# A change to a kernel

A Trainium2 kernel in Tile for eight cores. Each change is traced through the code before it is run; then its result is given, and at the end why.

## The inputs

From the reference program:

~~~python
D_MODEL = 1024
BATCH = 1
SEQ = 1024
DEPTH = 1
HEAD_DIM = 64
A_HEADS = 4
A_VDIM = 2 * HEAD_DIM
B_HEADS = 8
B_KV_HEADS = 2
B_WINDOW = 128
C_HEADS = 8
C_KV_HEADS = 2
CMP_BLOCK = 32
CMP_STRIDE = 16
CMP_HIDDEN = 256
SEL_BLOCK = 64
N_SELECT = 16
C_WINDOW = 512
MIX_WIDTH = B_HEADS * HEAD_DIM
N_BRANCH = 3
D_FF = 4 * D_MODEL
NUM_BUCKETS = 32
MAX_DISTANCE = 128
TOTAL_HEADS = A_HEADS + B_HEADS + C_HEADS
Q_BLOCK = 128
SEL_Q_BLOCK = 64
NEG_INF = -1e30
FORCE_BONUS = 1e4
EPS = 1e-6
SPLIT_SIZES = (
    A_HEADS * 2 * HEAD_DIM,
    A_HEADS * 2 * HEAD_DIM,
    A_HEADS * A_VDIM,
    B_HEADS * HEAD_DIM,
    B_KV_HEADS * HEAD_DIM,
    B_KV_HEADS * HEAD_DIM,
    C_HEADS * HEAD_DIM,
    6 * C_KV_HEADS * HEAD_DIM,
    C_HEADS * 3,
    N_BRANCH * D_MODEL,
)
IN_COLS = sum(SPLIT_SIZES)
kernel_name = 'hybrid_gated_diffattn_swa_nsa'
_drawn_inputs = setup_float32
def setup_float32(seed: int = 0) -> dict:
    key = jax.random.key(0)
    ks = jax.random.split(key, 17)
    def nrm(k, shape, scale):
        return jax.random.normal(k, shape, jnp.float32) * scale
    return {
        'x': nrm(ks[0], (BATCH, SEQ, D_MODEL), 1.0),
        'w_in': nrm(ks[1], (DEPTH, D_MODEL, IN_COLS), D_MODEL ** -0.5),
        'qk_gain': 1.0 + nrm(ks[2], (DEPTH, 8, HEAD_DIM), 0.1),
        'diff_lambda': nrm(ks[3], (DEPTH, 4, HEAD_DIM), 0.1),
        'diff_subln': 1.0 + nrm(ks[4], (DEPTH, A_VDIM), 0.1),
        'sinks': nrm(ks[5], (DEPTH, B_HEADS), 0.5),
        'cmp_pos': nrm(ks[6], (DEPTH, 2, CMP_BLOCK, HEAD_DIM), 0.5),
        'cmp_w1': nrm(ks[7], (DEPTH, 2, CMP_BLOCK * HEAD_DIM, CMP_HIDDEN), (CMP_BLOCK * HEAD_DIM) ** -0.5),
        'cmp_w2': nrm(ks[8], (DEPTH, 2, CMP_HIDDEN, HEAD_DIM), CMP_HIDDEN ** -0.5),
        'w_branch': nrm(ks[9], (DEPTH, N_BRANCH, MIX_WIDTH, D_MODEL), MIX_WIDTH ** -0.5),
        'w_out': nrm(ks[10], (DEPTH, D_MODEL, D_MODEL), D_MODEL ** -0.5),
        'norm_mix': 1.0 + nrm(ks[11], (DEPTH, D_MODEL), 0.1),
        'norm_mlp': 1.0 + nrm(ks[12], (DEPTH, D_MODEL), 0.1),
        'w_up': nrm(ks[13], (DEPTH, D_MODEL, D_FF), D_MODEL ** -0.5),
        'w_down': nrm(ks[14], (DEPTH, D_FF, D_MODEL), D_FF ** -0.5),
        'rel_bias': nrm(ks[15], (NUM_BUCKETS, TOTAL_HEADS), 0.5),
    }
def setup_float32(seed=0):
    import zlib
    import numpy as np
    out = dict(_drawn_inputs(seed))
    spreads = {}
    factors = {'diff_lambda': 8.0, 'sinks': 8.0}
    for name, (base, spread) in spreads.items():
        noise = np.random.default_rng([zlib.crc32(name.encode()), seed]).standard_normal(out[name].shape)
        drawn = base * np.exp(spread * noise) if base else spread * noise
        out[name] = __import__('jax').numpy.asarray(drawn.astype(out[name].dtype))
    for name, factor in factors.items():
        out[name] = (out[name] * factor).astype(out[name].dtype)
    return out
def setup_inputs():
    return {k: jnp.asarray(v).astype(jnp.bfloat16) for k, v in setup_float32(0).items()}
~~~

## The kernel

This version passes the check below. Parts that the changes do not touch are left out, as marked.

~~~python
import contextlib
import math
import ml_dtypes
import numpy as np
import concourse.bass as bass
import concourse.tile as tile
from concourse import mybir
BF = mybir.dt.bfloat16
F32 = mybir.dt.float32
ALU = mybir.AluOpType
ACT = mybir.ActivationFunctionType
AX = mybir.AxisListType
GROUPS = [list(range(8))]
NEG = -1e30
EPS = 1e-6
LAM_INIT = 0.8 - 0.6 * math.exp(0.0)
VOFF = 640
F1 = 640 + 328
VA, VB, VS, VW, VG = VOFF, VOFF + 129, VOFF + 194, VOFF + 259, VOFF + 324
SAFE = 60.0
def input_shard_spec():
    return {"x": (None, ("core_a", "core_b", "hbm"), None)}
def _bucket(n):
    n = np.maximum(n, 0)
    nf = np.maximum(n, 1).astype(np.float32)
    large = 16 + (np.log(nf / np.float32(16)) / np.float32(math.log(8.0)) * 16).astype(np.int32)
    return np.where(n < 16, n, np.minimum(large, 31))
def _constants():
    c = np.zeros((128, 1536), np.float32)
    c[:, 0:128] = np.eye(128)
    c[:, 128:256] = np.eye(128)[::-1]
    r = np.arange(128)[:, None]
    k = np.arange(128)[None, :]
    c[:, 256:384] = np.where(r >= k, NEG, 0.0)
    u = np.arange(119)[None, :] - 56
    c[:, 384:503] = np.where(16 * u <= r - 31, 0.0, NEG)
    c[:, 503] = (np.arange(128) >= 31).astype(np.float32)
    t = np.arange(1024)[None, :]
    c[:, 512:1536] = np.where(16 * r + 31 <= t, 0.0, NEG)
    return c
def _onehot():
    dist = np.arange(384) - 127
    b = _bucket(dist)
    out = np.zeros((33, 2, 384), np.float32)
    for j in range(383):
        for s in range(2):
            if not (dist[j] >= 0 and (s == 0 or dist[j] < 128)):
                out[32, s, j] = 1.0
                continue
            out[b[j], s, j] += 1.0
            if s == 0:
                out[31, s, j] -= 1.0
    return out.reshape(33, 768)
def _bc(ap, shape):
    return ap.broadcast_to(list(shape))
def kernel(tc, ins, outs):
    nc = tc.nc
    out = outs[0]
    pid = nc.gpsimd.partition_id()
    x = ins["x"][0]
    w_in = ins["w_in"][0].rearrange("(k p) c -> p k c", p=128)
    cdram = nc.inline_tensor(_constants().astype(ml_dtypes.bfloat16), name="consts")
    odram = nc.inline_tensor(_onehot().astype(ml_dtypes.bfloat16), name="onehot")
    gdram = nc.dram_tensor("gband", [40, 384], BF)
    es = contextlib.ExitStack()
    with es:
        cp = es.enter_context(tc.sbuf_pool(name="const", bufs=1))
        wp = es.enter_context(tc.sbuf_pool(name="weights", bufs=8))
        big = es.enter_context(tc.sbuf_pool(name="big", bufs=1))
        wk = es.enter_context(tc.sbuf_pool(name="work", bufs=2))
        sm = es.enter_context(tc.sbuf_pool(name="small", bufs=4))
        ps_s = es.enter_context(tc.psum_pool(name="ps_s", bufs=3))
        ps_o = es.enter_context(tc.psum_pool(name="ps_o", bufs=2))
        def S():
            return ps_s.tile([128, 1024], F32, name="s", tag="s")
        def T():
            return ps_s.tile([128, 1024], BF, name="t", tag="s")
        def O():
            return ps_o.tile([128, 512], F32, name="o")
        xt = big.tile([128, 1024], BF, name="xt")
        nc.sync.dma_start(out=xt[:], in_=x)
        def wload(src, n=512):
            t = wp.tile([128, 8, 512], BF, name="w")
            if src.shape[1] == 4:
                nc.sync.dma_start(out=t[:].rearrange("p (k a) c -> p k (a c)", a=2), in_=src)
            else:
                nc.sync.dma_start(out=t[:, :, 0:n], in_=src)
            return t
        gld = nc.gpsimd.dma_start
        cst = cp.tile([128, 1536], BF, name="cst")
        gmix = cp.tile([128, 1024], BF, name="gmix")
        gld(out=gmix[:], in_=ins["norm_mix"][0:1, :].broadcast_to([128, 1024]))
        gld(out=cst[:], in_=cdram[:, :])
        gains = cp.tile([128, 8, 64], BF, name="gains")
        gld(out=gains[:], in_=ins["qk_gain"][0:1].broadcast_to([128, 8, 64]))
        ident = cst[:, 0:128]
        anti = cst[:, 128:256]
        qkv_cols = [(0, 512), (512, 512), (1024, 512), (1536, 512), (2048, 256), (2304, 512), (2816, 512), (3328, 280)]
        wq = [wload(w_in[:, :, c0:c0 + n], n) for c0, n in qkv_cols]
        ohm = cp.tile([33, 768], BF, name="ohm")
        gld(out=ohm[:], in_=odram[:, :])
        rb = cp.tile([33, 20], BF, name="rb")
        nc.vector.memset(rb[:], NEG)
        gld(out=rb[0:32, :], in_=ins["rel_bias"][:, :])
        prm = cp.tile([1, 648], BF, name="prm")
        gld(out=prm[:, 0:640], in_=ins["rel_bias"][:, :].rearrange("a b -> (a b)").unsqueeze(0))
        gld(out=prm[:, 640:648], in_=ins["sinks"][0:1, :])
        cpos = cp.tile([32, 2, 64], BF, name="cpos")
        gld(out=cpos[:], in_=ins["cmp_pos"][0].rearrange("a b c -> b a c"))
        cw2 = cp.tile([128, 2, 2, 64], BF, name="cw2")
        gld(out=cw2[:], in_=ins["cmp_w2"][0].rearrange("a (k p) d -> p a k d", p=128))
        dlam = cp.tile([128, 4, 64], BF, name="dlam")
        gld(out=dlam[:], in_=ins["diff_lambda"][0:1].broadcast_to([128, 4, 64]))
        subln = cp.tile([128, 128], BF, name="subln")
        gld(out=subln[:], in_=ins["diff_subln"][0:1].broadcast_to([128, 128]))
        gmlp = cp.tile([128, 1024], BF, name="gmlp")
        gld(out=gmlp[:], in_=ins["norm_mlp"][0:1].broadcast_to([128, 1024]))
        sink = cp.tile([128, 1], BF, name="sink")
        nc.gpsimd.dma_start(out=sink[:], in_=ins["sinks"][0:1, bass.ds(pid, 1)].broadcast_to([128, 1]))
        wm = [wload(w_in[:, :, 3608 + 512 * i:3608 + 512 * (i + 1)]) for i in range(2)]
        cw1 = []
        for hv in range(2):
            t = big.tile([128, 16, 256], BF, name=f"cw1{hv}", tag=f"e{hv}")
            for a in range(2):
                nc.sync.dma_start(out=t[a * 64:(a + 1) * 64], in_=ins["cmp_w1"][0, a, hv * 1024:(hv + 1) * 1024].rearrange("(j d) h -> d j h", d=64))
            cw1.append(t)
        wm += [wload(w_in[:, :, 3608 + 512 * i:3608 + 512 * (i + 1)]) for i in range(2, 6)]
        def rstd_of(ss, n, d, tag):
            ms = sm.tile([128, n], F32, name="ms" + tag)
            nc.vector.tensor_scalar(out=ms[:], in0=ss, scalar1=1.0 / d, scalar2=EPS, op0=ALU.mult, op1=ALU.add)
            sd = sm.tile([128, n], F32, name="sd" + tag)
            nc.scalar.activation(sd[:], ms[:], ACT.Sqrt)
            rs = sm.tile([128, n], F32, name="rs" + tag)
            nc.vector.reciprocal(rs[:], sd[:])
            return rs
        def rms_T(src, g, tag):
            junk = wk.tile([128, 1024], BF, name="junk", tag="h")
            ss = sm.tile([128, 1], F32, name="ss")
            nc.scalar.activation(junk[:], src, ACT.Square, accum_out=ss[:])
            rs = rstd_of(ss[:], 1, 1024, "x")
            h = wk.tile([128, 1024], BF, name="h", tag="h")
            nc.vector.scalar_tensor_tensor(out=h[:], in0=src, scalar=rs[:], in1=g, op0=ALU.mult, op1=ALU.mult)
            pt = T()
            for k in range(8):
                nc.tensor.transpose(pt[:, k * 128:(k + 1) * 128], h[:, k * 128:(k + 1) * 128], ident)
            hT = big.tile([128, 8, 128], BF, name="hT" + tag, tag={"a": "hTa", "b": "ptc"}[tag])
            nc.vector.tensor_copy(hT[:].rearrange("p a b -> p (a b)"), pt[:])
            return hT
        hT = rms_T(xt[:], gmix[:], "a")
        band = cp.tile([20, 2, 384], BF, name="band")
        for s in range(2):
            pb = O()
            nc.tensor.matmul(pb[0:20, 0:384], rb[:], ohm[:, s * 384:(s + 1) * 384], start=True, stop=True)
            nc.vector.tensor_copy(band[:, s, :], pb[0:20, 0:384])
        gld(out=gdram[:, :].rearrange("(h s) u -> h s u", s=2), in_=band[:])
        hank = []
        for nm, row in (("hA", (pid // 2) * 2), ("hB", (pid + 4) * 2 + 1), ("hC", (pid + 12) * 2)):
            t = cp.tile([128, 256], BF, name=nm)
            g0 = gdram[bass.ds(row, 1), 0:256]
            gld(out=t[:], in_=bass.AP(g0.tensor, g0.offset, [[1, 128], [1, 256]]))
            hank.append(t)
        hA, hB, hC = hank
        gcomb = cp.tile([128, 5, 64], F32, name="gcomb")
        for i, (a, b) in enumerate(((0, 1), (2, 3), (4, 5), (4, 6), (4, 7))):
            nc.vector.scalar_tensor_tensor(out=gcomb[:, i, :], in0=gains[:, a, :], scalar=0.125, in1=gains[:, b, :], op0=ALU.mult, op1=ALU.mult)
        bnd = sm.tile([1, 4], F32, name="bnd")
        nc.vector.tensor_reduce(bnd[:, 0:1], gcomb[0:1].rearrange("p a b -> p (a b)"), AX.X, ALU.max, apply_absolute_value=True)
        nc.vector.tensor_reduce(bnd[:, 1:2], prm[:, 0:640], AX.X, ALU.max, apply_absolute_value=True)
        nc.vector.tensor_reduce(bnd[:, 2:3], prm[:, 640:648], AX.X, ALU.max, apply_absolute_value=True)
        nc.vector.tensor_scalar(out=bnd[:, 0:1], in0=bnd[:, 0:1], scalar1=64.5, scalar2=None, op0=ALU.mult)
        nc.vector.scalar_tensor_tensor(out=bnd[:, 0:1], in0=bnd[:, 1:2], scalar=2.0, in1=bnd[:, 0:1], op0=ALU.mult, op1=ALU.add)
        nc.vector.tensor_tensor(bnd[:, 0:1], bnd[:, 0:1], bnd[:, 2:3], ALU.max)
        flag = cp.tile([1, 1], mybir.dt.int32, name="flag")
        nc.vector.tensor_scalar(out=flag[:], in0=bnd[:, 0:1], scalar1=SAFE, scalar2=None, op0=ALU.is_le)
        def proj(w, n):
            p = S()
            for k in range(8):
                nc.tensor.matmul(p[:, 0:n], hT[:, k, :], w[:, k, 0:n], start=(k == 0), stop=(k == 7))
            return p
        src1 = big.tile([128, 8, F1], BF, name="src1", tag="src1")
        stgt = big.tile([128, 3, 8, 128], BF, name="stgt", tag="z1")
        stg = [stgt[:, i] for i in range(3)]
        stk = big.tile([128, 2, 2, 128], BF, name="stk")
        def head_rstd(p, nh, tag):
            sq = wk.tile([128, 512], F32, name="sq", tag="sq", bufs=3)
            nc.scalar.activation(sq[:, 0:nh * 64], p, ACT.Square)
            ss = sm.tile([128, 8], F32, name="ssq")
            nc.vector.tensor_reduce(ss[:, 0:nh], sq[:, 0:nh * 64].rearrange("p (h d) -> p h d", d=64), AX.X, ALU.add)
            return rstd_of(ss[:, 0:nh], nh, 64, "q")
        def qnorm(p, nh, dst, gi):
            rs = head_rstd(p, nh, "q")
            pv = p.rearrange("p (h d) -> p h d", d=64)
            rb_ = _bc(rs[:].unsqueeze(2), [128, nh, 64])
            if gi is None:
                nc.vector.tensor_tensor(dst, pv, rb_, ALU.mult)
            else:
                t = wk.tile([128, 8, 64], BF, name="kn", tag="kn")
                nc.vector.tensor_tensor(t[:, 0:nh], pv, rb_, ALU.mult)
                return t
            return None
        def gmul(eng, dst, t, gi, shape):
            eng.tensor_tensor(dst, t, _bc(gcomb[:, gi, :].unsqueeze(1), shape), ALU.mult)
        p = proj(wq[0], 512)
# ... lines 204 to 233 left out
        cgt = wk.tile([128, 24], F32, name="cgt")
# ... lines 235 to 244 left out
        pt = T()
        for a in range(2):
            for g in range(2):
                j = a * 2 + g
                nc.tensor.transpose(pt[:, j * 128:(j + 1) * 128], stk[:, a, g, :], ident)
        for a in range(2):
            for g in range(2):
                j = a * 2 + g
                e = nc.vector.tensor_copy if g else nc.scalar.copy
                e(src1[:, g * 4:(g + 1) * 4, 384 + a * 128:512 + a * 128], _bc(pt[:, j * 128:(j + 1) * 128].unsqueeze(1), [128, 4, 128]))
        dst1 = big.tile([128, 8, F1], BF, name="dst1")
        def a2a(dst, src, f):
            with tc.collective(replica_groups=GROUPS, shared_outs=[dst[:]], sems=1) as cc:
                inc = cc.remote_dma_broadcast_einops(dst[:], src[:], remote_sem=cc.sems[0], rearrange="R p S f -> S p R f")
                cc.wait_inc(cc.sems[0], inc, acquire=[dst[:]])
        a2a(dst1, src1, F1)
        gate = big.tile([128, 3072], BF, name="gate", tag="gate")
        def mgate(i):
            p = proj(wm[i], 512)
            th = wk.tile([128, 512], BF, name="th")
            nc.scalar.activation(th[:], p[:, 0:512], ACT.Tanh, scale=0.5)
            nc.vector.tensor_scalar(out=gate[:, i * 512:(i + 1) * 512], in0=th[:], scalar1=1.0, scalar2=0.5, op0=ALU.add, op1=ALU.mult)
        for i in range(2):
            mgate(i)
        wb = [wload(ins["w_branch"][0, n].rearrange("(k p) c -> p k c", p=128)) for n in range(3)]
        wo = [wload(ins["w_out"][0].rearrange("(k p) c -> p k c", p=128)[:, :, i * 512:(i + 1) * 512]) for i in range(2)]
        pposT = T()
        nc.tensor.transpose(pposT[:, 0:32], cpos[:].rearrange("p a d -> p (a d)"), cst[0:32, 0:32])
        posT = cp.tile([128, 32], BF, name="posT")
        nc.vector.tensor_copy(posT[:], pposT[:, 0:32])
        xc = big.tile([128, 32, 64], BF, name="xc", tag="m4")
        raw = big.tile([128, 16, 64], BF, name="raw", tag="m2")
        nc.vector.tensor_copy(raw[:].rearrange("p j (r n) -> p r n j", n=8), dst1[:, :, 512:640].rearrange("p r (n j) -> p r n j", j=16))
        for hf in range(2):
            nc.vector.tensor_tensor(
                xc[:, hf * 16:(hf + 1) * 16, 0:63], raw[:, :, hf:hf + 63],
                _bc(posT[:, hf * 16:(hf + 1) * 16].unsqueeze(2), [128, 16, 63]), ALU.add)
        vc = cp.tile([64, 65], BF, name="vc")
        nc.vector.memset(vc[:], 1.0)
        kcT = cp.tile([64, 64], BF, name="kcT")
        mhalf = cp.tile([128, 8], F32, name="mhalf")
        nc.vector.memset(mhalf[:], -0.5)
        src2 = big.tile([128, 8, 256], BF, name="src2")
        def compress():
            u = wk.tile([128, 4, 64], F32, name="gu", tag="kn0", bufs=1)
            for a in range(2):
                po = O()
                for hf in range(2):
                    for j in range(32):
                        nc.tensor.matmul(po[:, hf * 64:hf * 64 + 63], cw1[j // 16][a * 64:(a + 1) * 64, j % 16, hf * 128:(hf + 1) * 128],
                                         xc[a * 64:(a + 1) * 64, j, 0:63], start=(j == 0), stop=(j == 31))
                nc.vector.tensor_copy(u[:, 2 * a:2 * a + 2, 0:63], po[:, 0:128].rearrange("p (h n) -> p h n", n=64)[:, :, 0:63])
            uv = u[:, :, 0:63]
            u2 = wk.tile([128, 4, 64], F32, name="gu2", tag="kn1", bufs=2)
            u3 = wk.tile([128, 4, 64], F32, name="gu3", tag="kn1", bufs=2)
            gel = wk.tile([128, 4, 64], BF, name="gel", bufs=1)
            nc.vector.tensor_tensor(u2[:, :, 0:63], uv, uv, ALU.mult)
            nc.vector.tensor_scalar(out=u2[:, :, 0:63], in0=u2[:, :, 0:63], scalar1=0.044715, scalar2=1.0, op0=ALU.mult, op1=ALU.add)
            nc.vector.tensor_tensor(u3[:, :, 0:63], u2[:, :, 0:63], uv, ALU.mult)
            nc.scalar.activation(u3[:, :, 0:63], u3[:, :, 0:63], ACT.Tanh, scale=math.sqrt(2.0 / math.pi))
            nc.vector.scalar_tensor_tensor(out=gel[:, :, 0:63], in0=u3[:, :, 0:63], scalar=1.0, in1=uv, op0=ALU.add, op1=ALU.mult)
            pk = O()
            for a in range(2):
                for hf in range(2):
                    nc.tensor.matmul(pk[0:63, a * 64:(a + 1) * 64], gel[:, 2 * a + hf, 0:63], cw2[:, a, hf, :], start=(hf == 0), stop=(hf == 1))
            kcv = wk.tile([64, 128], F32, name="kcv", bufs=1)
            nc.vector.tensor_scalar_mul(kcv[0:63, :], pk[0:63, 0:128], 0.5)
            nc.vector.tensor_copy(vc[0:63, 0:64], kcv[0:63, 64:128])
            ksq = wk.tile([64, 64], F32, name="ksq", bufs=1)
            kss = sm.tile([64, 1], F32, name="kss")
            nc.scalar.activation(ksq[0:63, :], kcv[0:63, 0:64], ACT.Square, accum_out=kss[0:63, :])
            nc.vector.tensor_scalar(out=kss[0:63, :], in0=kss[0:63, :], scalar1=1.0 / 64, scalar2=EPS, op0=ALU.mult, op1=ALU.add)
            krs = sm.tile([64, 1], F32, name="krs")
            nc.gpsimd.tensor_tensor(krs[0:63, :], kss[0:63, :], mhalf[0:63, 0:1], ALU.pow)
            kcn = wk.tile([64, 64], BF, name="kcn", bufs=1)
            nc.vector.scalar_tensor_tensor(out=kcn[0:63, :], in0=kcv[0:63, 0:64], scalar=krs[0:63, :], in1=gcomb[0:63, 2, :], op0=ALU.mult, op1=ALU.mult)
            pt = T()
            nc.tensor.transpose(pt[0:64, 0:63], kcn[0:63, :], cst[0:63, 0:63])
            nc.vector.tensor_copy(kcT[:, 0:63], pt[0:64, 0:63])
        def attend_plain():
            esk = sm.tile([128, 5], F32, name="esk")
            nc.vector.memset(esk[:], 0.0)
            nc.vector.memset(esk[:, 2:3], 1e-35)
            nc.scalar.activation(esk[:, 1:2], sink[:], ACT.Exp)
            kinds = {"A": (0, 0, 1, hA, 8), "B": (64, 0, 1, hB, 2), "S": (0, 2, 3, hC, 8), "W": (64, 2, 3, hC, 5)}
            where = {}
            def step(j, segs):
                sp = S()
                off = 0
                mm = []
                for kind, kb in segs:
                    row, qt, kt, hk, span = kinds[kind]
                    q1 = min(8, kb + span)
                    c = off
                    for q in range(kb, q1 if kb < 7 or kind in "AS" else kb):
                        where[kind, kb, q] = (j, off + (q - kb) * 128)
                    def pieces(n):
                        r = []
                        o = off
                        while o < off + n * 128:
                            e = min(off + n * 128, (o // 512 + 1) * 512)
                            r.append((o, e))
                            o = e
                        return r
                    n = q1 - kb
                    if kb == 7 and kind == "W":
                        for k_ in ("W", "B"):
                            where[k_, 7, 7] = (j, 256 + 128 * (k_ == "B"))
                        off = 512
                    for o, e in pieces(n):
                        qa = kb + (o - off) // 128
                        qe = kb + (e - off) // 128
                        mm.append((sp[:, o:e], dst1[row:row + 64, kb, kt * 128:(kt + 1) * 128], dst1[row:row + 64, qa:qe, qt * 128:(qt + 1) * 128], True))
                    for o, e in pieces(min(n, 2)):
                        mm.append((sp[:, o:e], anti, hk[:, o - off:e - off], False))
                    if kind == "W" and n == 5:
                        mm.append((sp[:, off + 512:off + 640], cst[:, 256:384], ident, False))
                    off += n * 128
                for i_, (o_, l_, r_, first) in enumerate(mm):
                    nc.tensor.matmul(o_, l_, r_, start=first, stop=True, skip_group_check=True)
                src = sp[:, 0:off]
                if segs[0] == ("A", 7):
                    off = 512
                    src = sp[:].rearrange("p (a b) -> p a b", a=2)[:, :, 0:256]
                if j <= 7:
                    pt = ptall[:, pto[0]:pto[0] + off]
                    pto[0] += off
                else:
                    pt = big.tile([128, off], BF, name=f"pt{j}", tag=f"pt{j}")[:]
                nc.scalar.activation(pt if off != 512 or segs[0][1] != 7 else pt.rearrange("p (a b) -> p a b", a=2), src, ACT.Exp)
                pts[j] = pt
            pts = {}
            pto = [0]
            ptall = big.tile([128, 8 * F1], BF, name="ptall", tag="src1")
            plan = [[("A", 0)], [("S", 0)], [("W", 0), ("B", 0)]]
            for kb in (1, 2, 3):
                plan += [[("A", kb)], [("S", kb)], [("W", kb), ("B", kb)]]
            for kb in (4, 5):
                plan += [[("A", kb), ("S", kb)], [("W", kb), ("B", kb)]]
            for kb in (6, 7):
                plan += [[("A", kb), ("S", kb), ("W", kb), ("B", kb)]]
            done = 0
            def finish_block(i):
                po = O()
                for kind, lo, c0, v0, dv in (("A", 0, 0, VA, 129), ("B", max(0, i - 1), 129, VB, 65), ("S", 0, 259, VS, 65), ("W", max(0, i - 4), 324, VW, 65)):
                    for kb in range(lo, i + 1):
                        j, c = where[kind, kb, i]
                        nc.tensor.matmul(po[:, c0:c0 + dv], pts[j][:, c:c + 128], dst1[:, kb, v0:v0 + dv], start=(kb == lo), stop=(kb == i), skip_group_check=True)
                nc.tensor.matmul(po[:, 194:259], ptc[0:63, i * 128:(i + 1) * 128], vc[0:63, :], start=True, stop=True, skip_group_check=True)
                rs = sm.tile([128, 5], F32, name="rs5")
                nc.vector.tensor_tensor(rs[:], po[:, 128:389:65], esk[:], ALU.add)
                nc.vector.reciprocal(rs[:], rs[:])
                nc.vector.tensor_tensor(rs[:, 2:5], rs[:, 2:5], dst1[:, i, VG:VG + 3], ALU.mult)
                nc.vector.tensor_scalar_mul(src2[:, i, 0:128], po[:, 0:128], rs[:, 0:1])
                nc.vector.tensor_scalar_mul(src2[:, i, 128:192], po[:, 129:193], rs[:, 1:2])
                acc = wk.tile([128, 64], F32, name="acc")
                nc.vector.tensor_scalar_mul(acc[:], po[:, 194:258], rs[:, 2:3])
                nc.vector.scalar_tensor_tensor(out=acc[:], in0=po[:, 259:323], scalar=rs[:, 3:4], in1=acc[:], op0=ALU.mult, op1=ALU.add)
                nc.vector.scalar_tensor_tensor(out=src2[:, i, 192:256], in0=po[:, 324:388], scalar=rs[:, 4:5], in1=acc[:], op0=ALU.mult, op1=ALU.add)
            for j, segs in enumerate(plan):
                step(j, segs)
                if j == 1:
                    compress()
                if j == 3:
                    sp = S()
                    for h in range(2):
                        o_ = sp[0:63, h * 512:(h + 1) * 512]
                        nc.tensor.matmul(o_, kcT[:, 0:63], dst1[0:64, h * 4:(h + 1) * 4, 256:384], start=True, stop=False, skip_group_check=True)
                        nc.tensor.matmul(o_, ident[0:63, 0:63], cst[0:63, 512 + h * 512:1024 + h * 512], start=False, stop=True, skip_group_check=True)
                    ptc = big.tile([64, 1024], BF, name="ptc", tag="ptc")
                    nc.scalar.activation(ptc[0:63, :], sp[0:63, :], ACT.Exp)
                while j >= 5 and all((k_, done, done) in where for k_ in "ASWB") and done < 8:
                    finish_block(done)
                    done += 1
            for i in range(2, 6):
                mgate(i)
        def attend_max():
            compress()
            def scores(i, qrow, qt, krow, kt, lo, hk, far_mask):
                nk = (i + 1 - lo) * 128
                sp = S()
                q = dst1[qrow:qrow + 64, i, qt * 128:(qt + 1) * 128]
                mm = []
                for b0 in range(lo, i + 1, 4):
                    b1 = min(b0 + 4, i + 1)
                    c0 = (b0 - lo) * 128
                    mm.append((sp[:, c0:c0 + (b1 - b0) * 128], q, dst1[krow:krow + 64, b0:b1, kt * 128:(kt + 1) * 128], c0 // 512))
                for kb in (i - 1, i):
# ... lines 433 to 435 left out
                    hcol = 128 if kb == i - 1 else 0
                    mm.append((sp[:, c0:c0 + 128], hk[:, hcol:hcol + 128], anti, c0 // 512))
                if far_mask:
                    mm.append((sp[:, 0:128], ident, cst[:, 256:384], 0))
                mm.sort(key=lambda m: m[3])
                for j, (o_, l_, r_, bank) in enumerate(mm):
                    first = j == 0 or mm[j - 1][3] != bank
                    last = j == len(mm) - 1 or mm[j + 1][3] != bank
                    nc.tensor.matmul(o_, l_, r_, start=first, stop=last, skip_group_check=True)
                return sp, nk
            def softmax_pv(sp, nk, vfn, dv, extra_max=None):
                nm = sm.tile([128, 1], F32, name="nm")
                nc.vector.tensor_reduce(nm[:], sp[:, 0:nk], AX.X, ALU.max, negate=True)
                if extra_max is not None:
                    nc.vector.tensor_tensor(nm[:], nm[:], extra_max, ALU.min)
                pr = big.tile([128, 1024], BF, name="pr", tag="pt12")
                rs = sm.tile([128, 1], F32, name="rsum")
                nc.scalar.activation(pr[:, 0:nk], sp[:, 0:nk], ACT.Exp, bias=nm[:], accum_out=rs[:])
                pt = T()
                nb = (nk + 127) // 128
                for b in range(nb):
                    w = min(128, nk - b * 128)
                    nc.tensor.transpose(pt[0:w, b * 128:(b + 1) * 128], pr[:, b * 128:b * 128 + w], ident)
                pT = big.tile([128, 1024], BF, name="pT", tag="pt16")
                w = min(128, nk)
                nc.vector.tensor_copy(pT[0:w, 0:nb * 128], pt[0:w, 0:nb * 128])
                po = O()
                for b in range(nb):
                    nc.tensor.matmul(po[:, 0:dv], pT[0:w, b * 128:(b + 1) * 128], vfn(b), start=(b == 0), stop=(b == nb - 1))
                return po, rs, nm
            nsink = cp.tile([128, 1], F32, name="nsink")
            nc.vector.tensor_scalar_mul(nsink[:], sink[:], -1.0)
            for i in range(8):
                sp, nk = scores(i, 0, 0, 0, 1, 0, hA, False)
                po, rs, _ = softmax_pv(sp, nk, lambda b: dst1[:, b, VA:VA + 128], 128)
                ri = sm.tile([128, 1], F32, name="ri")
                nc.vector.reciprocal(ri[:], rs[:])
                nc.vector.tensor_scalar_mul(src2[:, i, 0:128], po[:, 0:128], ri[:])
                lo = max(0, i - 1)
                sp, nk = scores(i, 64, 0, 64, 1, lo, hB, False)
                po, rs, nm = softmax_pv(sp, nk, lambda b: dst1[:, lo + b, VB:VB + 64], 64, nsink[:])
                es_ = sm.tile([128, 1], F32, name="es")
                nc.scalar.activation(es_[:], sink[:], ACT.Exp, bias=nm[:])
                nc.vector.tensor_tensor(es_[:], es_[:], rs[:], ALU.add)
                ri = sm.tile([128, 1], F32, name="ri")
                nc.vector.reciprocal(ri[:], es_[:])
                nc.vector.tensor_scalar_mul(src2[:, i, 128:192], po[:, 0:64], ri[:])
                gt = sm.tile([128, 3], F32, name="gt")
# ... lines 484 to 488 left out
                ri = sm.tile([128, 1], F32, name="ri")
# ... lines 490 to 493 left out
                acc = wk.tile([128, 64], F32, name="acc")
# ... lines 495 to 497 left out
                ri = sm.tile([128, 1], F32, name="ri")
# ... lines 499 to 504 left out
                ri = sm.tile([128, 1], F32, name="ri")
# ... lines 506 to 514 left out
        dst2 = big.tile([128, 8, 256], BF, name="dst2")
# ... lines 516 to 518 left out
        lt = wk.tile([128, 2, 64], F32, name="lt", bufs=1)
        lv = dlam[:].rearrange("p (a b) d -> p a b d", b=2)
        nc.vector.tensor_tensor(lt[:], lv[:, :, 0, :], lv[:, :, 1, :], ALU.mult)
        ls = sm.tile([128, 2], F32, name="ls")
        nc.vector.tensor_reduce(ls[:], lt[:], AX.X, ALU.add)
        nc.scalar.activation(ls[:], ls[:], ACT.Exp)
        nlam = cp.tile([128, 1], F32, name="nlam")
        nc.vector.tensor_tensor(nlam[:], ls[:, 1:2], ls[:, 0:1], ALU.subtract)
        nc.vector.tensor_scalar_add(nlam[:], nlam[:], -LAM_INIT)
        mix = big.tile([128, 12, 128], BF, name="mix", tag="z1")
        oa = wk.tile([128, 4, 128], F32, name="oa", tag="sq", bufs=3)
        d2 = dst2[:].rearrange("p (h c) f -> p h c f", c=2)
        nc.vector.scalar_tensor_tensor(out=oa[:], in0=d2[:, :, 1, 0:128], scalar=nlam[:], in1=d2[:, :, 0, 0:128], op0=ALU.mult, op1=ALU.add)
        osq = wk.tile([128, 4, 128], F32, name="osq", tag="sq", bufs=3)
        nc.scalar.activation(osq[:], oa[:], ACT.Square)
        oss = sm.tile([128, 4], F32, name="oss")
        nc.vector.tensor_reduce(oss[:], osq[:], AX.X, ALU.add)
        nc.vector.tensor_scalar(out=oss[:], in0=oss[:], scalar1=1.0 / 128, scalar2=EPS, op0=ALU.mult, op1=ALU.add)
        ors = sm.tile([128, 4], F32, name="ors")
# ... lines 538 to 543 left out
        mixT = big.tile([128, 12, 128], BF, name="mixT")
# ... lines 545 to 549 left out
        y = big.tile([128, 1024], F32, name="y", tag="m4")
        yb = wk.tile([128, 1024], BF, name="yb", tag="h")
        for n in range(3):
# ... lines 553 to 556 left out
            for hf in range(2):
# ... lines 558 to 561 left out
                else:
                    t = wk.tile([128, 512], F32, name="yt", tag="sq", bufs=3)
                    nc.vector.tensor_tensor(t[:], p[:, c], g_, ALU.mult)
                    nc.vector.tensor_tensor((y if n == 1 else yb)[:, c], t[:], y[:, c], ALU.add)
        pt = T()
        for k in range(8):
            nc.tensor.transpose(pt[:, k * 128:(k + 1) * 128], yb[:, k * 128:(k + 1) * 128], ident)
        yT = big.tile([128, 8, 128], BF, name="yT", tag="m2")
        nc.vector.tensor_copy(yT[:].rearrange("p a b -> p (a b)"), pt[:])
        x2 = big.tile([128, 1024], F32, name="x2")
        p = S()
        for hf in range(2):
# ... lines 574 to 578 left out
        aT = big.tile([128, 32, 128], BF, name="aT", tag="gate")
        for i in range(8):
# ... lines 581 to 584 left out
            rl = wk.tile([128, 512], BF, name="rl", tag="th")
# ... lines 586 to 588 left out
        for hf in range(2):
# ... lines 590 to 593 left out
            fin = big.tile([128, 512], BF, name=f"fin{hf}", tag=f"pt{9 + hf}")
            nc.vector.tensor_tensor(fin[:], pf[:], x2[:, c], ALU.add)
            ev = big.tile([128, 8, 512], BF, name=f"every{hf}", tag=f"e{hf}")
# ... lines 597 to 601 left out
~~~

## The check

Each version is built for the chip and then run in the instruction-level simulator with its race detector on. The run must end, and the outputs must be finite and agree with the reference within bounds. A version can fail by a data race, a semaphore race, a deadlock, NaN or inf, wrong values, a read of memory that it has not written, or a refusal by the build. The simulator fills memory that was never written with NaN and refuses most reads of bytes that still belong to an earlier tile. Tile gives a tile its slot at its first write; tiles of one tag take their slots in the order in which the code first writes them, while other ready work may be reordered; a deadlock over slots is found when the kernel is built.

## Change 1, to the kernel above

~~~diff
--- before.py
+++ after.py
@@ -26,7 +26,7 @@
     large = 16 + (np.log(nf / np.float32(16)) / np.float32(math.log(8.0)) * 16).astype(np.int32)
     return np.where(n < 16, n, np.minimum(large, 31))
 def _constants():
-    c = np.zeros((128, 1536), np.float32)
+    c = np.zeros((128, 1792), np.float32)
     c[:, 0:128] = np.eye(128)
     c[:, 128:256] = np.eye(128)[::-1]
     r = np.arange(128)[:, None]
@@ -36,7 +36,8 @@
     c[:, 384:503] = np.where(16 * u <= r - 31, 0.0, NEG)
     c[:, 503] = (np.arange(128) >= 31).astype(np.float32)
     t = np.arange(1024)[None, :]
-    c[:, 512:1536] = np.where(16 * r + 31 <= t, 0.0, NEG)
+    c[:, 512:1536] = (16 * r + 31 <= t).astype(np.float32)
+    c[:, 1536:1664] = (k < r).astype(np.float32)
     return c
 def _onehot():
     dist = np.arange(384) - 127
@@ -65,7 +66,7 @@
     es = contextlib.ExitStack()
     with es:
         cp = es.enter_context(tc.sbuf_pool(name="const", bufs=1))
-        wp = es.enter_context(tc.sbuf_pool(name="weights", bufs=8))
+        wp = es.enter_context(tc.sbuf_pool(name="weights", bufs=7))
         big = es.enter_context(tc.sbuf_pool(name="big", bufs=1))
         wk = es.enter_context(tc.sbuf_pool(name="work", bufs=2))
         sm = es.enter_context(tc.sbuf_pool(name="small", bufs=4))
@@ -86,17 +87,19 @@
             else:
                 nc.sync.dma_start(out=t[:, :, 0:n], in_=src)
             return t
-        gld = nc.gpsimd.dma_start
-        cst = cp.tile([128, 1536], BF, name="cst")
+        gld = nc.sync.dma_start
         gmix = cp.tile([128, 1024], BF, name="gmix")
         gld(out=gmix[:], in_=ins["norm_mix"][0:1, :].broadcast_to([128, 1024]))
-        gld(out=cst[:], in_=cdram[:, :])
-        gains = cp.tile([128, 8, 64], BF, name="gains")
-        gld(out=gains[:], in_=ins["qk_gain"][0:1].broadcast_to([128, 8, 64]))
+        cst = cp.tile([128, 1792], BF, name="cst")
+        gld(out=cst[:, 0:128], in_=cdram[:, 0:128])
         ident = cst[:, 0:128]
         anti = cst[:, 128:256]
         qkv_cols = [(0, 512), (512, 512), (1024, 512), (1536, 512), (2048, 256), (2304, 512), (2816, 512), (3328, 280)]
-        wq = [wload(w_in[:, :, c0:c0 + n], n) for c0, n in qkv_cols]
+        wq = [wload(w_in[:, :, c0:c0 + n], n) for c0, n in qkv_cols[0:2]]
+        gains = cp.tile([128, 8, 64], BF, name="gains")
+        gld(out=gains[:], in_=ins["qk_gain"][0:1].broadcast_to([128, 8, 64]))
+        wq += [wload(w_in[:, :, c0:c0 + n], n) for c0, n in qkv_cols[2:5]]
+        gld(out=cst[:, 128:1792], in_=cdram[:, 128:1792])
         ohm = cp.tile([33, 768], BF, name="ohm")
         gld(out=ohm[:], in_=odram[:, :])
         rb = cp.tile([33, 20], BF, name="rb")
@@ -117,6 +120,7 @@
         gld(out=gmlp[:], in_=ins["norm_mlp"][0:1].broadcast_to([128, 1024]))
         sink = cp.tile([128, 1], BF, name="sink")
         nc.gpsimd.dma_start(out=sink[:], in_=ins["sinks"][0:1, bass.ds(pid, 1)].broadcast_to([128, 1]))
+        wq += [wload(w_in[:, :, c0:c0 + n], n) for c0, n in qkv_cols[5:8]]
         wm = [wload(w_in[:, :, 3608 + 512 * i:3608 + 512 * (i + 1)]) for i in range(2)]
         cw1 = []
         for hv in range(2):
@@ -147,19 +151,6 @@
             nc.vector.tensor_copy(hT[:].rearrange("p a b -> p (a b)"), pt[:])
             return hT
         hT = rms_T(xt[:], gmix[:], "a")
-        band = cp.tile([20, 2, 384], BF, name="band")
-        for s in range(2):
-            pb = O()
-            nc.tensor.matmul(pb[0:20, 0:384], rb[:], ohm[:, s * 384:(s + 1) * 384], start=True, stop=True)
-            nc.vector.tensor_copy(band[:, s, :], pb[0:20, 0:384])
-        gld(out=gdram[:, :].rearrange("(h s) u -> h s u", s=2), in_=band[:])
-        hank = []
-        for nm, row in (("hA", (pid // 2) * 2), ("hB", (pid + 4) * 2 + 1), ("hC", (pid + 12) * 2)):
-            t = cp.tile([128, 256], BF, name=nm)
-            g0 = gdram[bass.ds(row, 1), 0:256]
-            gld(out=t[:], in_=bass.AP(g0.tensor, g0.offset, [[1, 128], [1, 256]]))
-            hank.append(t)
-        hA, hB, hC = hank
         gcomb = cp.tile([128, 5, 64], F32, name="gcomb")
         for i, (a, b) in enumerate(((0, 1), (2, 3), (4, 5), (4, 6), (4, 7))):
             nc.vector.scalar_tensor_tensor(out=gcomb[:, i, :], in0=gains[:, a, :], scalar=0.125, in1=gains[:, b, :], op0=ALU.mult, op1=ALU.mult)
@@ -258,6 +249,27 @@
                 inc = cc.remote_dma_broadcast_einops(dst[:], src[:], remote_sem=cc.sems[0], rearrange="R p S f -> S p R f")
                 cc.wait_inc(cc.sems[0], inc, acquire=[dst[:]])
         a2a(dst1, src1, F1)
+        band = cp.tile([20, 2, 384], BF, name="band")
+        for s in range(2):
+            pb = O()
+            nc.tensor.matmul(pb[0:20, 0:384], rb[:], ohm[:, s * 384:(s + 1) * 384], start=True, stop=True)
+            nc.vector.tensor_copy(band[:, s, :], pb[0:20, 0:384])
+        nc.gpsimd.dma_start(out=gdram[:, :].rearrange("(h s) u -> h s u", s=2), in_=band[:])
+        hank = []
+        for nm, row in (("hA", (pid // 2) * 2), ("hB", (pid + 4) * 2 + 1), ("hC", (pid + 12) * 2)):
+            t = cp.tile([128, 256], BF, name=nm)
+            g0 = gdram[bass.ds(row, 1), 0:256]
+            nc.gpsimd.dma_start(out=t[:], in_=bass.AP(g0.tensor, g0.offset, [[1, 128], [1, 256]]))
+            hank.append(t)
+        hA, hB, hC = hank
+        ebs = []
+        for nm, hk in zip("ABC", hank):
+            pb = O()
+            nc.tensor.matmul(pb[:, 0:256], anti, hk[:], start=True, stop=True)
+            eb = cp.tile([128, 256], BF, name="eb" + nm)
+            nc.scalar.activation(eb[:], pb[:, 0:256], ACT.Exp)
+            ebs.append(eb)
+        eA, eB, eC = ebs
         gate = big.tile([128, 3072], BF, name="gate", tag="gate")
         def mgate(i):
             p = proj(wm[i], 512)
@@ -287,13 +299,14 @@
         src2 = big.tile([128, 8, 256], BF, name="src2")
         def compress():
             u = wk.tile([128, 4, 64], F32, name="gu", tag="kn0", bufs=1)
+            pos_ = [O(), O()]
+            for hf in range(2):
+                for jj in range(32):
+                    for a in range(2):
+                        nc.tensor.matmul(pos_[a][:, hf * 64:hf * 64 + 63], cw1[jj // 16][a * 64:(a + 1) * 64, jj % 16, hf * 128:(hf + 1) * 128],
+                                         xc[a * 64:(a + 1) * 64, jj, 0:63], start=(jj == 0), stop=(jj == 31))
             for a in range(2):
-                po = O()
-                for hf in range(2):
-                    for j in range(32):
-                        nc.tensor.matmul(po[:, hf * 64:hf * 64 + 63], cw1[j // 16][a * 64:(a + 1) * 64, j % 16, hf * 128:(hf + 1) * 128],
-                                         xc[a * 64:(a + 1) * 64, j, 0:63], start=(j == 0), stop=(j == 31))
-                nc.vector.tensor_copy(u[:, 2 * a:2 * a + 2, 0:63], po[:, 0:128].rearrange("p (h n) -> p h n", n=64)[:, :, 0:63])
+                nc.vector.tensor_copy(u[:, 2 * a:2 * a + 2, 0:63], pos_[a][:, 0:128].rearrange("p (h n) -> p h n", n=64)[:, :, 0:63])
             uv = u[:, :, 0:63]
             u2 = wk.tile([128, 4, 64], F32, name="gu2", tag="kn1", bufs=2)
             u3 = wk.tile([128, 4, 64], F32, name="gu3", tag="kn1", bufs=2)
@@ -326,63 +339,58 @@
             nc.vector.memset(esk[:], 0.0)
             nc.vector.memset(esk[:, 2:3], 1e-35)
             nc.scalar.activation(esk[:, 1:2], sink[:], ACT.Exp)
-            kinds = {"A": (0, 0, 1, hA, 8), "B": (64, 0, 1, hB, 2), "S": (0, 2, 3, hC, 8), "W": (64, 2, 3, hC, 5)}
+            kinds = {"A": (0, 0, 1, eA, 8), "B": (64, 0, 1, eB, 2), "S": (0, 2, 3, eC, 8), "W": (64, 2, 3, eC, 5)}
             where = {}
             def step(j, segs):
                 sp = S()
                 off = 0
                 mm = []
+                band = []
                 for kind, kb in segs:
-                    row, qt, kt, hk, span = kinds[kind]
-                    q1 = min(8, kb + span)
-                    c = off
-                    for q in range(kb, q1 if kb < 7 or kind in "AS" else kb):
-                        where[kind, kb, q] = (j, off + (q - kb) * 128)
-                    def pieces(n):
-                        r = []
-                        o = off
-                        while o < off + n * 128:
-                            e = min(off + n * 128, (o // 512 + 1) * 512)
-                            r.append((o, e))
-                            o = e
-                        return r
-                    n = q1 - kb
-                    if kb == 7 and kind == "W":
-                        for k_ in ("W", "B"):
-                            where[k_, 7, 7] = (j, 256 + 128 * (k_ == "B"))
-                        off = 512
-                    for o, e in pieces(n):
+                    row, qt, kt, eb, span = kinds[kind]
+                    n = min(8, kb + span) - kb
+                    for q in range(n):
+                        where[kind, kb, kb + q] = (j, off + q * 128)
+                    band.append((off, min(n, 2) * 128, eb[:, 0:min(n, 2) * 128]))
+                    if kind == "W" and n == 5:
+                        band.append((off + 512, 128, cst[:, 1536:1664]))
+                    o = off
+                    while o < off + n * 128:
+                        e = min(off + n * 128, (o // 512 + 1) * 512)
                         qa = kb + (o - off) // 128
                         qe = kb + (e - off) // 128
-                        mm.append((sp[:, o:e], dst1[row:row + 64, kb, kt * 128:(kt + 1) * 128], dst1[row:row + 64, qa:qe, qt * 128:(qt + 1) * 128], True))
-                    for o, e in pieces(min(n, 2)):
-                        mm.append((sp[:, o:e], anti, hk[:, o - off:e - off], False))
-                    if kind == "W" and n == 5:
-                        mm.append((sp[:, off + 512:off + 640], cst[:, 256:384], ident, False))
+                        mm.append((sp[:, o:e], dst1[row:row + 64, kb, kt * 128:(kt + 1) * 128], dst1[row:row + 64, qa:qe, qt * 128:(qt + 1) * 128]))
+                        o = e
                     off += n * 128
-                for i_, (o_, l_, r_, first) in enumerate(mm):
-                    nc.tensor.matmul(o_, l_, r_, start=first, stop=True, skip_group_check=True)
-                src = sp[:, 0:off]
-                if segs[0] == ("A", 7):
-                    off = 512
-                    src = sp[:].rearrange("p (a b) -> p a b", a=2)[:, :, 0:256]
-                if j <= 7:
-                    pt = ptall[:, pto[0]:pto[0] + off]
-                    pto[0] += off
-                else:
-                    pt = big.tile([128, off], BF, name=f"pt{j}", tag=f"pt{j}")[:]
-                nc.scalar.activation(pt if off != 512 or segs[0][1] != 7 else pt.rearrange("p (a b) -> p a b", a=2), src, ACT.Exp)
-                pts[j] = pt
+                def post():
+                    if j in inall:
+                        pt = ptall[:, pto[0]:pto[0] + off]
+                        pto[0] += off
+                    else:
+                        pt = big.tile([128, off], BF, name=f"pt{j}", tag=f"pt{j}")[:]
+                    nc.scalar.activation(pt, sp[:, 0:off], ACT.Exp)
+                    for o, n, eb in band:
+                        nc.vector.tensor_tensor(pt[:, o:o + n], pt[:, o:o + n], eb, ALU.mult)
+                    pts[j] = pt
+                return mm, post
+            def run(steps):
+                made = [step(j, segs) for j, segs in steps]
+                for x in range(4):
+                    for mm, _ in made:
+                        if x < len(mm):
+                            o_, l_, r_ = mm[x]
+                            nc.tensor.matmul(o_, l_, r_, start=True, stop=True, skip_group_check=True)
+                for _, post in made:
+                    post()
             pts = {}
             pto = [0]
             ptall = big.tile([128, 8 * F1], BF, name="ptall", tag="src1")
-            plan = [[("A", 0)], [("S", 0)], [("W", 0), ("B", 0)]]
-            for kb in (1, 2, 3):
-                plan += [[("A", kb)], [("S", kb)], [("W", kb), ("B", kb)]]
-            for kb in (4, 5):
-                plan += [[("A", kb), ("S", kb)], [("W", kb), ("B", kb)]]
-            for kb in (6, 7):
-                plan += [[("A", kb), ("S", kb), ("W", kb), ("B", kb)]]
+            inall = (0, 1, 2, 3, 4, 5, 6, 7)
+            plan = []
+            for kb in range(4):
+                plan += [[[("A", kb)], [("W", kb), ("B", kb)]], [[("S", kb)]]]
+            for kb in range(4, 8):
+                plan += [[[("A", kb), ("S", kb)], [("W", kb), ("B", kb)]]]
             done = 0
             def finish_block(i):
                 po = O()
@@ -401,19 +409,20 @@
                 nc.vector.tensor_scalar_mul(acc[:], po[:, 194:258], rs[:, 2:3])
                 nc.vector.scalar_tensor_tensor(out=acc[:], in0=po[:, 259:323], scalar=rs[:, 3:4], in1=acc[:], op0=ALU.mult, op1=ALU.add)
                 nc.vector.scalar_tensor_tensor(out=src2[:, i, 192:256], in0=po[:, 324:388], scalar=rs[:, 4:5], in1=acc[:], op0=ALU.mult, op1=ALU.add)
-            for j, segs in enumerate(plan):
-                step(j, segs)
-                if j == 1:
+            j = 0
+            for grp in plan:
+                run([(j + x, segs) for x, segs in enumerate(grp)])
+                j += len(grp)
+                if j == 3:
                     compress()
-                if j == 3:
+                if j == 5:
                     sp = S()
                     for h in range(2):
-                        o_ = sp[0:63, h * 512:(h + 1) * 512]
-                        nc.tensor.matmul(o_, kcT[:, 0:63], dst1[0:64, h * 4:(h + 1) * 4, 256:384], start=True, stop=False, skip_group_check=True)
-                        nc.tensor.matmul(o_, ident[0:63, 0:63], cst[0:63, 512 + h * 512:1024 + h * 512], start=False, stop=True, skip_group_check=True)
+                        nc.tensor.matmul(sp[0:63, h * 512:(h + 1) * 512], kcT[:, 0:63], dst1[0:64, h * 4:(h + 1) * 4, 256:384], start=True, stop=True, skip_group_check=True)
                     ptc = big.tile([64, 1024], BF, name="ptc", tag="ptc")
                     nc.scalar.activation(ptc[0:63, :], sp[0:63, :], ACT.Exp)
-                while j >= 5 and all((k_, done, done) in where for k_ in "ASWB") and done < 8:
+                    nc.vector.tensor_tensor(ptc[0:63, :], ptc[0:63, :], cst[0:63, 512:1536], ALU.mult)
+                while j >= 6 and done < 8 and all((k_, done, done) in where for k_ in "ASWB"):
                     finish_block(done)
                     done += 1
             for i in range(2, 6):
@@ -448,7 +457,7 @@
                 nc.vector.tensor_reduce(nm[:], sp[:, 0:nk], AX.X, ALU.max, negate=True)
                 if extra_max is not None:
                     nc.vector.tensor_tensor(nm[:], nm[:], extra_max, ALU.min)
-                pr = big.tile([128, 1024], BF, name="pr", tag="pt12")
+                pr = big.tile([128, 1024], BF, name="pr", tag="pt10")
                 rs = sm.tile([128, 1], F32, name="rsum")
                 nc.scalar.activation(pr[:, 0:nk], sp[:, 0:nk], ACT.Exp, bias=nm[:], accum_out=rs[:])
                 pt = T()
@@ -456,7 +465,7 @@
                 for b in range(nb):
                     w = min(128, nk - b * 128)
                     nc.tensor.transpose(pt[0:w, b * 128:(b + 1) * 128], pr[:, b * 128:b * 128 + w], ident)
-                pT = big.tile([128, 1024], BF, name="pT", tag="pt16")
+                pT = big.tile([128, 1024], BF, name="pT", tag="pt12")
                 w = min(128, nk)
                 nc.vector.tensor_copy(pT[0:w, 0:nb * 128], pt[0:w, 0:nb * 128])
                 po = O()
~~~

### Trace

1. Hunks in order.
- `_constants`: 1792 columns; 512:1536 becomes a 0/1 mask, and 1536:1664 becomes `(k < r)`.
- Pool `weights`: 8 to 7 slots.
- `gld` becomes `nc.sync.dma_start`; `cst` is loaded in two parts, and `wq` in three batches among the parameter loads.
- The band/Hankel block moves after `a2a(dst1, src1, F1)`, keeps gpsimd DMA, and adds `ebA`, `ebB`, `ebC` from O() tiles.
- `compress`: two O() tiles, `a` innermost.
- `step`/`run`: Exp first, then a multiply by `eb`; a new `plan`; `inall`.
- Main loop: counts 3, 5, 6; `ptc` is masked by multiplication.
- `attend_max`: tags of `pr` and `pT` become pt10 and pt12.

2. Constants. Does the fifth W block keep the same entries? The old matmul took `cst[:, 256:384]` as lhsT and `ident` as rhs, so output (key m, query n) got NEG where n >= m. The new mask keeps query k < key r. These agree. The compressed mask has the same (r, t) layout as before, with 1 for 0.0 and 0 for NEG. Columns 256:384 still hold NEG for `scores`. Whether the omitted lines of `attend_max` read 512:1536 is not visible.

3. Loads and first readers. `rms_T` needs `xt`, `gmix` and `ident`; all three are queued before `wq[0]`. `gains` follows `wq[1]` and feeds `gcomb` under the same name. `anti` and the masks lie in `cst[:, 128:1792]`, loaded before their readers in code. Tile makes each reader wait for the DMA, whichever engine issues it. Every moved load keeps its dtype and has no accumulate or transpose, so the Trainium skill's division allows SP to issue it. `cw2` has four dims, but strides 16384 and 8192 with count 2 merge into one dim. The Trainium skill names no dimension limit that this meets. `sink` stays on gpsimd with `pid`.

4. Can seven weight slots deadlock? Indices are wq 0..7, wm 8..13, wb 14..16, wo 17..18. `wq[7]` needs one release; `p = proj(wq[0], 512)` gives it and needs only earlier loads. Index 8 needs a second release, and so on; the omitted projection lines can use the eight in any order, since all eight are resident once wq[0] is free. After all wq are released, six wm and wb0 fill seven slots. wb1 and wb2 take the slots of wm0 and wm1, read by `mgate(0)` and `mgate(1)` before the attention. wo0 and wo1 need wm2 and wm3, read by `for i in range(2, 6)` at the end of `attend_plain`. Is that a cycle? Nothing in the attention reads wo or wb. With eight slots wo1 already had to wait for wm2, so the dependence across the branch is not new in kind; wo0 joins it. The omitted tail of `attend_max` cannot be judged.

5. Moved band block. `band` is made from `rb` and `ohm`, both loaded. The write to `gdram` and the three Hankel reads stay on gpsimd and in that code order, with the tensor named by `g0.tensor`, so the tracked dependence is the former one. No data flows between `a2a` and this block, and every core reaches `a2a` without `hank`. Then `pb[:, 0:256]` is fully written by a 128-column stationary `anti`, and ScalarE reads PSUM and writes bf16 SBUF, which is legal. Element (r, c) is g[127-r+c], distance c-r; the largest index is 382, inside 384. Masked entries are about -1e30, so Exp gives 0 and not NaN.

6. `compress`. The first matmuls write pos_[0], then pos_[1], each in its own ps_o bank; earlier `pb` tiles release after their Exp. a=0 uses rows 0:64 and a=1 rows 64:128, that is, different row tiles. The Trainium skill warns that two row tiles must not write one bank at once; here the banks differ. Within one bank, hf=0 runs jj 0..31 to the end before hf=1 starts. The hf=1 start clears bits of a finished group, not its data. `pk = O()` waits for the copy out of pos_[0], which follows both groups; no cycle.

7. `run`, PSUM. First group: j0 = A0, 1024 columns in two pieces at rows 0:64; j1 = W0 as 0:512, 512:640, and B0 640:896, rows 64:128. The two `sp` tiles are distinct two-bank slots of three. Middle, kb=5: A 0:384, S 384:512 and 512:768; W 0:384, B 384:512 and 512:640. That is three pieces each, under `range(4)`. Last, kb=7: 256 columns each, two pieces. Does any bank receive both row tiles? A and S always use row 0, W and B row 64, in separate tiles, so no bank does while its `sp` tile is live. Each region gets exactly one matmul with start, so nothing depends on cleared bits.

8. `post`, buffers. ptall takes j0..j7: 1024+896+1024+896+896+896+768+896 = 7296, against 8*968 = 7744. Tiles j8..j19: 768, 640, 896, 640, 1024, 768, 768, 640, 512, 512, 256, 256 = 7680 elements. `pr` raises pt10 from 896 to 1024, giving 7808. The old tags pt8..pt17 total 896+640+640+896+1024+768+768+640+1024+512 = 7808. The rest is +512 bytes for `cst`, +1536 for `eb`, and -8192 for a weight slot, so space shrinks. `fin0` and `fin1` on pt9 and pt10 fit in 512 elements and come after the attention.

9. Names and closures. `off`, `band` and `sp` are per call of `step`; `j` is its parameter; `inall`, `ptall` and `pts` exist before `run` is called. The `x` in `run` is local, and `finish_block` has its own `j`. No stale binding is read.

10. Values. Is Exp before the mask safe? The flag bounds scores by SAFE = 60, and `gcomb` bounds the unbiased part, so Exp stays finite in bf16 and times 0 gives 0. Blocks beyond the second need no bias, since s=0 has bucket 31 subtracted; B has only two blocks. For kb=7 one block takes `eb[:, 0:128]`. The multiply is bf16 SBUF tensor_tensor, both inputs starting at partition 0, ordered after Exp by Tile on the same bytes. Rounding `eb` to bf16 adds a small relative error of the size pt already has.

11. Main loop. j goes 2, 3 (`compress`), 5 (`ptc`), 6. At 6, kb 0 and 1 are done for all kinds, so blocks 0 and 1 finish with `ptc` and `vc` written. Then 8 has no S2; 9 gives block 2, 12 block 3, and 14, 16, 18, 20 give 4..7. W at kb, kb+4 is recorded for n=5. `ptc` rows 0:63 are written, masked and read; with all weights zero the sum is 0 and `esk` 1e-35 keeps the reciprocal finite, as its consumer multiplies zero.

12. No fault was found. The riskiest new access is the interleaving of 64-row tiles in `run` and `compress`; distinct `sp` and `pos_` tiles per row tile close it. Residual doubt lies in the omitted lines and the seven-slot order across the branch. The forecast is a pass.

Verdict before the run: it passes the check (chance of passing: 82 in 100).

### Result

The version passed the check.

## Why change 1 passed

A near version was refused by the build:

~~~text
ValueError: Not enough space for pool "small" with 2.625 kb per partition, max_allocated=0 in MemoryType.SB. There was 1.6875 kb per partition left
Pool allocated at kernel.py:89
~~~

From that version to this one:

~~~diff
--- before.py
+++ after.py
@@ -67,5 +67,5 @@
     with es:
         cp = es.enter_context(tc.sbuf_pool(name="const", bufs=1))
-        wp = es.enter_context(tc.sbuf_pool(name="weights", bufs=8))
+        wp = es.enter_context(tc.sbuf_pool(name="weights", bufs=7))
         big = es.enter_context(tc.sbuf_pool(name="big", bufs=1))
         wk = es.enter_context(tc.sbuf_pool(name="work", bufs=2))
~~~

The build's allocation of "small" is where this version could most easily have broken. The printed growth per partition is 512 bytes from `cst = cp.tile([128, 1792], BF, name="cst")`, 256 columns wider, and 1536 bytes from three `eb = cp.tile([128, 256], BF, name="eb" + nm)`. That is 2048 bytes. The `pt` tags outside `ptall` stay level: 7808 elements before, and 7680 plus 128 for `pr` on `pt10` now. `pT` on `pt12` adds none, since that tag already holds 1024.

With `bufs=8` the message says "small" needs 2.625 kb and 1.6875 kb is left, a shortfall of 0.9375 kb, or 960 bytes. That agrees with the growth if the earlier kernel had 1088 bytes spare.

One weight tile, `[128, 8, 512]` in bf16, takes 8192 bytes per partition. `bufs=7` frees it, covers the 960 and leaves about 7232. The rule, that the SBUF pools open together must fit in a partition, agrees with the message.

The seven slots do not deadlock, as the passing run shows: `wo0` now takes the slot of `wm2` and `wo1` that of `wm3`, both read by `mgate` at the end of `attend_plain`.

On a chip. No chip run of this version is shown, and a pass in the simulator leaves that open.

The trace in hindsight. Step 8 closed the space risk: +512, +1536, -8192 and level `pt` tags recount correctly. It did not total the whole of SBUF, so it could not show that eight slots would fail; the near version's message supplies that. Step 4 closed the cost of the smaller pool by counting releases. One reason in step 4 is false as worded: seven slots never hold all eight `wq` tiles. Once `wq[0]` is free the other seven are resident, so their order is free only if the omitted lines do not read `wq[0]` again. Steps 2 and 4 left omitted lines open: other readers of columns 512:1536, and the tail of `attend_max`. The pass settles that the build found no slot deadlock. Whether `attend_max` gives right values is not shown, as it is not printed that this run took that branch.

To carry over. When a change adds constant tiles to a nearly full SBUF and drops a buffer slot in the same edit, add the growth in bytes against the freed slot, then recount which earlier tile each later load must wait for.
